# A change to a kernel

A Trainium2 kernel in raw Bass. Each change is traced through the code before it is run; then its result is given, and at the end why.

## The inputs

From the reference program:

~~~python
D_MODEL = 2048
BATCH = 1
SEQ = 256
DEPTH = 2
F32 = jnp.float32
ALPHA = (2.0 * DEPTH) ** 0.25
BETA = (8.0 * DEPTH) ** -0.25
RWKV_HEAD_DIM = 64
RWKV_DIM = D_MODEL // 2
RWKV_HEADS = RWKV_DIM // RWKV_HEAD_DIM
DECAY_LORA = 96
ICL_LORA = 96
GATE_LORA = 256
W_DECAY_SCALE = 0.606531
RWKV_GN_EPS = 64e-5
RWKV_SHIFT_COLS = 3 * RWKV_DIM + DECAY_LORA + ICL_LORA + GATE_LORA
GLA_HEADS = 4
GLA_VDIM = D_MODEL // 2
GLA_KDIM = GLA_VDIM // 2
GLA_DK = GLA_KDIM // GLA_HEADS
GLA_DV = GLA_VDIM // GLA_HEADS
GLA_GATE_LORA = 16
GLA_GATE_NORMALIZER = 16.0
GLA_CHUNK = 64
AB_IN = RWKV_SHIFT_COLS + 2 * GLA_KDIM + GLA_VDIM + GLA_GATE_LORA + GLA_VDIM
AB_OUT = RWKV_DIM + GLA_VDIM
DIFF_HEAD_DIM = 64
DIFF_V_DIM = 2 * DIFF_HEAD_DIM
DIFF_HEADS = D_MODEL // DIFF_V_DIM
DIFF_Q_DIM = DIFF_HEADS * 2 * DIFF_HEAD_DIM
DIFF_VDIM_TOT = DIFF_HEADS * DIFF_V_DIM
Q_BLOCK = 128
ROPE_THETA = 10000.0
D_FF = -(-(8 * D_MODEL) // (3 * 256)) * 256
N_EVEN = (DEPTH + 1) // 2
~~~

The reference program's inputs, by name, type and shape:

~~~text
x: float32 [1, 256, 2048]
c: float32 [1, 2048]
ada_w: float32 [2, 2, 2048, 6144]
ada_b: float32 [2, 2, 6144]
ln_g: float32 [2, 2, 2048]
ln_b: float32 [2, 2, 2048]
ffn_w_in: float32 [2, 2048, 11264]
ffn_w_out: float32 [2, 5632, 2048]
ab_w_in: float32 [1, 2048, 6608]
ab_w_out: float32 [1, 2048, 2048]
rwkv_mu: float32 [1, 3520]
rwkv_w0: float32 [1, 2, 1024]
rwkv_w_up: float32 [1, 2, 96, 1024]
rwkv_a0: float32 [1, 1024]
rwkv_a_up: float32 [1, 96, 1024]
rwkv_g_up: float32 [1, 256, 1024]
rwkv_k_k: float32 [1, 1024]
rwkv_k_a: float32 [1, 1024]
rwkv_r_k: float32 [1, 16, 64]
rwkv_gn_g: float32 [1, 1024]
rwkv_gn_b: float32 [1, 1024]
gla_gate_up: float32 [1, 2, 16, 512]
gla_gate_b: float32 [1, 2, 512]
gla_norm_g: float32 [1, 256]
diff_w_in: float32 [1, 2048, 6144]
diff_w_out: float32 [1, 2048, 2048]
diff_lambda: float32 [1, 4, 64]
diff_subln_g: float32 [1, 128]
~~~

## The kernel

This version passes the check below. Parts that the changes do not touch are left out, as marked.

~~~python
from contextlib import ExitStack
import numpy as np
import concourse.bass as bass
from concourse import mybir
ALU = mybir.AluOpType
ACT = mybir.ActivationFunctionType
F32 = mybir.dt.float32
F32R = mybir.dt.float32r
AX_X = mybir.AxisListType.X
P = 128
D = 2048
SEQ = 256
NT = SEQ // P
KT = D // P
W = 512
# ... lines 16 to 19 left out
RW = D // 2
PAIRS = RW // P
LORA = 96
GATE = 256
Z_WD = 3 * RW
# ... lines 25 to 27 left out
GH = 4
DK = 128
DV = 256
Z_K = Z_Q + GH * DK
Z_V = Z_K + GH * DK
Z_GG = Z_V + GH * DV
GLORA = 16
Z_OG = Z_GG + GLORA
Z = Z_OG + GH * DV
ABC = -(-Z // W)
CH = 64
NCH = SEQ // CH
NU = 2 * NCH
LEVELS = 6
# ... lines 42 to 45 left out
EPS = 1e-5
# ... lines 47 to 49 left out
T_GB, T_NG, T_SUB, T_C = 220, 228, 230, 231
T_ADA = 247
T_N = T_ADA + 192
TABS = (0, 128, 247, 343, 439)
C_ID, C_ONES, C_HEADS, C_SCORE, C_GLA, C_LEVEL, C_RESET, C_COS, C_SIN = (
# ... lines 55 to 66 left out
    same = p[:, None] // CH == p[None, :] // CH
# ... lines 68 to 86 left out
def build_trunk(nc, x_in, c_in, ada_w, ada_b, ln_g, ln_b, ffn_w_in, ffn_w_out, ab_w_in, ab_w_out,
# ... lines 88 to 90 left out
    with ExitStack() as ctx:
        def sb(name, shape, dt=F32, stack=ctx):
            return stack.enter_context(nc.sbuf_tensor("s_" + name, shape, dt))
        def sem(name):
            return ctx.enter_context(nc.semaphore(name))
        cst = sb("cst", [P, C_N])
        tab = sb("tab", [P, T_N])
# ... lines 98 to 102 left out
        small = sb("small", [P, 96])
# ... lines 104 to 109 left out
        xf = xt[:].rearrange("p a d -> p (a d)").rearrange("p (k t) -> p k t", t=SEQ)
# ... lines 111 to 126 left out
        r2 = ExitStack()
# ... lines 128 to 133 left out
        r2 = ExitStack()
        rows = sb("rows", [P, 4, P], stack=r2)
        r2.close()
        r2 = ExitStack()
# ... lines 138 to 169 left out
        R_dec = sb("R_dec", [P, 3, NCH, 2], stack=r2)
        r2.close()
# ... lines 172 to 189 stand in the diff
        A_pT = adawf[:, 2048:2560].rearrange("p (k t) -> p k t", t=SEQ)
        A_qkT = adawf[:, 2560:3584].rearrange("p (b j t) -> p b j t", b=2, t=SEQ)
        A_sq = adawf[:, 3584:3840].rearrange("p (i n) -> p i n", n=P)
# ... lines 193 to 201 stand in the diff
        R_up = rawf[:, 6 * NU * P:6 * NU * P + 5 * P].rearrange("p (a n) -> p a n", n=P)
        R_lora = rawf[:, 6 * NU * P + 5 * P:6 * NU * P + 5 * P + 4 * SEQ].rearrange("p (j t) -> p j t", t=SEQ)
        R_AB = [xf[:, 8 + 4 * b:12 + 4 * b].rearrange("p k (u s n) -> p (k u) s n", s=2, n=CH) for b in range(2)]
# ... lines 205 to 208 left out
        pa = ctx.enter_context(nc.psum_tensor("pa", [P, 2, W], F32))
        pb = ctx.enter_context(nc.psum_tensor("pb", [P, 2, W], F32))
        py = ctx.enter_context(nc.psum_tensor("py", [P, 2, W], F32))
        pt = ctx.enter_context(nc.psum_tensor("pt", [P, 2, W], F32))
# ... lines 213 to 221 stand in the diff
        level_masks = cst[:, C_LEVEL:C_LEVEL + 2 * LEVELS * CH].rearrange("p (d l n) -> p d l n", d=2, l=LEVELS)
        eye2 = cst[:, C_I2:C_I2 + CH]
        def level_mask(lv):
            return level_masks[:, :, lv].unsqueeze(2).to_broadcast((P, 2, NCH, CH))
# ... lines 226 to 269 left out
        v_turned = sem("v_turned")
        uv_ready = sem("uv_ready")
# ... lines 272 to 283 left out
        g_ready = sem("g_ready")
        ab_turned = sem("ab_turned")
        abt_ready = sem("abt_ready")
        q_done = sem("q_done")
        qc_ready = sem("qc_ready")
        first_ready = sem("first_ready")
        bonus_out = sem("bonus_out")
        vc_ready = sem("vc_ready")
        v_done = sem("v_done")
        w_done = sem("w_done")
        wc_ready = sem("wc_ready")
        tail_done = sem("tail_done")
# ... lines 296 to 300 left out
        gg_ready = sem("gg_ready")
        og_ready = sem("og_ready")
        gla_in = sem("gla_in")
        head_done = sem("head_done")
        g_logit = sem("g_logit")
        g_turned = sem("g_turned")
        g_qk = sem("g_qk")
# ... lines 308 to 310 left out
        g_logs = sem("g_logs")
        g_exps = sem("g_exps")
        g_prod = sem("g_prod")
# ... lines 314 to 316 left out
        g_attm = sem("g_attm")
        g_kv = sem("g_kv")
        g_states = sem("g_states")
        g_o = sem("g_o")
        g_sq = sem("g_sq")
        g_var = sem("g_var")
        g_rstd = sem("g_rstd")
        g_on = sem("g_on")
        g_oT = sem("g_oT")
        split_hi = sem("split_hi")
        split_lo = sem("split_lo")
# ... lines 328 to 370 left out
        s_ready = sem("s_ready")
        y_done = sem("y_done")
        y_ready = sem("y_ready")
# ... lines 374 to 384 left out
        def high(act, c, s, width=W):
            act.wait_ge(raw_in[s], c * 16 + (16 * FIRST_JOBS + 16))
            act.wait_ge(unit_done, c * 4 + s + 1)
            act.activation(wh[:, s % 2, :, 0:width], raw[:, s, :, 0:width], ACT.Copy).then_inc(hi_done, 1)
        def low(dve, c, s, width=W):
            dve.wait_ge(hi_done, c * 4 + s + 1)
            dve.tensor_tensor(wl[:, s % 2, :, 0:width], raw[:, s, :, 0:width],
                              wh[:, s % 2, :, 0:width].bitcast(F32), ALU.subtract).then_inc(lo_done, 1)
# ... lines 393 to 426 left out
        def part_cols(pe, g, bank=None):
# ... lines 428 to 435 left out
        def part_store(dve, g, bank=None):
# ... lines 437 to 449 left out
        def cond_store(dve, j, bank=None):
# ... lines 451 to 454 left out
        def multiply(pe, c, s, lhs, bank, width=W, start=True, stop=True, tile0=None, k0=None,
                     free=None):
# ... lines 457 to 472 left out
        def project(pe, c, n, lhs, done, free, bank, width=W, call=None, between=None, ready=None):
# ... lines 474 to 535 left out
        def gate_pe(pe, n, g, bank, late=False):
# ... lines 537 to 610 left out
        def out_sp(sp, c0, wv, first=0):
# ... lines 612 to 614 left out
        def out_act(act, c0, n0, n, ahead=0):
            end_load(act, n)
            for q in range(4):
                for s in range(4):
                    if q or s >= ahead:
                        high(act, c0 + q, s)
                    if q and s == 0:
# ... lines 622 to 624 left out
                        act.activation(ysum[:, 1, (q - 1) * W:q * W], pa[:, 1], ACT.Copy).then_inc(pa_free, 1)
# ... lines 626 to 628 left out
            act.wait_ge(pa_done, n0 + 4)
            act.activation(ysum[:, 0, 3 * W:], pa[:, 0], ACT.Copy).then_inc(pa_free, 1)
            act.wait_ge(unit_done, (c0 + 4) * 4 + 2)
            act.activation(ysum[:, 1, 3 * W:], pa[:, 1], ACT.Copy).then_inc(pa_free, 1)
        def out_dve(dve, c0, n0, n, ahead=0):
            for q in range(4):
                for s in range(4):
                    if q or s >= ahead:
                        low(dve, c0 + q, s)
                    if q and s == 2:
                        if n == 0:
                            dve.wait_ge(x_in_sem, 32)
                        dve.wait_ge(pa_free, 2 + 2 * (n0 + q))
# ... lines 642 to 652 stand in the diff
                x = qkv[:, i, at:at + D // 2].rearrange("p (n c f) -> p n c f", c=2, f=32)
                x1, x2 = x[:, :, 0], x[:, :, 1]
                t1, t2 = A_tmp[:, 0], A_tmp[:, 1]
                def wave(at):
# ... lines 657 to 923 left out
        def _(pool):
# ... lines 925 to 932 left out
            for c in range(PAIRS):
# ... lines 934 to 936 left out
                pool.tensor_tensor(small[:, 24:28], small[:, 16:20], half_neg.to_broadcast((P, NCH)),
# ... lines 938 to 943 stand in the diff
            for h in range(GH):
# ... lines 945 to 973 left out
        def _(act):
# ... lines 975 to 1066 left out
            def turned_ab(t, part):
                act.wait_ge(ab_turned, 2 * t + part + 1)
                bank = (P2, P3)[part]
                act.activation(R_AT[:, t % 2, part * NCH:(part + 1) * NCH].rearrange("p u s n -> p (u s n)"), bank,
                               ACT.Copy).then_inc(abt_ready, 1)
            def turned_v(t):
                act.wait_ge(v_turned, t + 1)
                act.activation(R_VV[:, t % 2].rearrange("p c n -> p (c n)"), P1[:, 0:SEQ], ACT.Copy).then_inc(uv_ready, 1)
            def level_v(t, lv):
                act.wait_ge(v_done, 5 * t + lv + 1)
                act.activation(flat(R_V), L2, ACT.Copy).then_inc(vc_ready, 1)
            def level_w(t, lv):
                act.wait_ge(w_done, 5 * t + lv)
                act.activation(flat(R_WF if lv == LEVELS - 1 else R_W), L3, ACT.Copy).then_inc(wc_ready, 1)
            def chain_x(c, i):
                act.wait_ge(x_done, 4 * c + i + 1)
                act.activation(flat(R_X), C1[:, 0:2 * CH], ACT.Copy).then_inc(xs_ready, 1)
            def chain_u(c, i):
                act.wait_ge(u_done, 4 * c + i + 1)
                act.activation(R_U[:, i:NU - i:NU - 1 - 2 * i], C1[:, 2 * CH:4 * CH].rearrange("p (d n) -> p d n", n=CH),
                               ACT.Copy, scale=-1.0).then_inc(u_ready, 1)
            def output(c):
                act.wait_ge(y_done, c + 1)
                if c:
                    act.wait_ge(ybd_ready, c)
# ... lines 1092 to 1098 stand in the diff
                act.activation(b, b, ACT.Exp, scale=-1.0)
            def gla_ln(pair):
                b = L_b[:, 2 * pair:2 * pair + 2]
                act.activation(b, b, ACT.Ln, bias=1.0).then_inc(g_soft, 1)
            def gla_qk(h):
# ... lines 1104 to 1158 stand in the diff
                    chain_x(c, 1)
                if lev:
# ... lines 1161 to 1207 stand in the diff
                    level_v(n, 0)
# ... lines 1209 to 1235 stand in the diff
            high(act, C_FFN0, 0)
            high(act, C_FFN0, 1)
# ... lines 1238 to 1247 left out
            def turned_qk(h):
# ... lines 1249 to 1251 left out
                act.activation(A_qkT[:, h % 2].rearrange("p j t -> p (j t)"), pt[:, 0], ACT.Copy).then_inc(at_T, 1)
            def exps(h):
# ... lines 1254 to 1256 left out
                for c in range(2):
                    for i in range(NT):
                        m = 2 * c + i
                        act.activation(A_p[:, h % 2, c, i], at_scores_bank(h, c)[:, i * SEQ:(i + 1) * SEQ], ACT.Exp,
                                       scale=0.125, bias=A_s[:, h % 4, 4 + m:5 + m],
                                       accum_out=A_s[:, h % 4, 8 + m:9 + m])
# ... lines 1263 to 1268 left out
            def squares(h):
                act.wait_ge(at_o, h + 1)
                for i in range(NT):
                    act.activation(A_sq[:, i], at_out_bank(h)[:, i * P:(i + 1) * P], ACT.Square,
                                   scale=A_s[:, h % 4, 12 + i:13 + i], accum_out=A_s[:, h % 4, 20 + i:21 + i])
                act.drain().then_inc(at_sq, 1)
            def split_high(m):
                act.wait_ge(at_scaled, 2 * m + 2)
                act.activation(hth[:, 2 * m:2 * m + 2], A_t2[:, m % 2], ACT.Copy).then_inc(at_hi, 1)
# ... lines 1278 to 1298 left out
        def _(dve):
# ... lines 1300 to 1421 left out
            def level_q(t, lv):
                dve.wait_ge(q_done, 5 * t + lv)
                dve.tensor_tensor(R_Q[:].rearrange("p (d c) n -> p d c n", d=2), by_chunk(L1), level_mask(lv),
                                  ALU.mult).then_inc(qc_ready, 1)
            def state(c, i):
# ... lines 1427 to 1437 left out
            def moments(c):
# ... lines 1439 to 1445 left out
                dve.tensor_scalar(small[:, 16:20], R_mv[:, :, 1], GN_EPS, None, ALU.add).then_inc(ys_var, 1)
            def normed(c):
                dve.wait_ge(ys_rstd, c + 1)
                for k in range(NCH):
                    ins = dve.tensor_scalar(R_yn[:, k], R_y[:, k], R_mv[:, k, 0:1], small[:, 24 + k:25 + k],
                                            ALU.subtract, ALU.mult)
                ins.then_inc(ybd_ready, 1)
            def finish(c):
                dve.wait_ge(yt_done, c + 1)
                dve.scalar_tensor_tensor(R_bonus[:, c % 3], P3[:, SEQ:W], tab[:, T_GNG + c:T_GNG + c + 1], R_bonus[:, c % 3],
                                         ALU.mult, ALU.add)
                dve.drain()
                dve.scalar_tensor_tensor(xf[:, c], R_bonus[:, c % 3], tab[:, T_GNB + c:T_GNB + c + 1], R_g[:, c % 4],
                                         ALU.add, ALU.mult).then_inc(tail_done, 1)
# ... lines 1460 to 1466 stand in the diff
                ins = dve.scalar_tensor_tensor(L_b[:, h], L_x[:, h], -1.0, L_x[:, h], ALU.mult, ALU.max)
                dve.drain()
                if h % 2:
                    ins.then_inc(g_x, 1)
                    x = L_x[:, h - 1:h + 1]
                    dve.tensor_scalar(x, x, 0.0, 1.0 / 16, ALU.min, ALU.mult)
            def logs(pair):
# ... lines 1474 to 1478 left out
                for h in range(2):
                    dve.tensor_tensor_scan(b[:, h, 0], reset, x[:, h, 0], 0.0, ALU.mult, ALU.add)
                    ins = dve.tensor_tensor_scan(b[:, h, 1][:, ::-1], reset, x[:, h, 1][:, ::-1], 0.0, ALU.mult, ALU.add)
                ins.then_inc(g_logs, 1)
            def prods(h):
# ... lines 1484 to 1497 stand in the diff
                    mask = cst[:, C_GLA + d * P:C_GLA + (d + 1) * P].unsqueeze(1).to_broadcast((P, NT, P))
                    ins = dve.scalar_tensor_tensor(L_att[:, h % 2, d],
                                                   G_att[:, d * SEQ:(d + 1) * SEQ].rearrange("p (i n) -> p i n", n=P), 3e38,
                                                   mask, ALU.min, ALU.mult)
                ins.then_inc(g_attm, 1)
            def states(h):
                dve.wait_ge(g_kv, h + 1)
                if h:
                    dve.wait_ge(g_o, h)
                for i in range(NCH - 1):
                    for d in range(2):
                        c = i if d == 0 else NCH - 1 - i
                        end = c * CH + (CH - 1 if d == 0 else 0)
# ... lines 1511 to 1517 left out
                dve.drain().then_inc(g_states, 1)
            def gated(h):
                dve.wait_ge(g_rstd, h + 1)
                if h == 0:
# ... lines 1522 to 1536 stand in the diff
                                  hth[:, 2 * g:2 * g + 2].bitcast(F32), ALU.subtract).then_inc(split_lo, 1)
# ... lines 1538 to 1581 stand in the diff
                    unit_keys(n)
                    factors(n)
                if lev:
                    level_q(t, 5)
                if front:
                    masked(n, 0)
                    masked(n, 1)
                    first(n)
                if lev:
                    cond_step(dve, 32 + 2 * t)
# ... lines 1592 to 1624 stand in the diff
            ffn_dve(dve, C_FFN0, 0, 0, 1, 48)
            end_dve(dve, 1, C_DIFF)
# ... lines 1627 to 1654 left out
            def split_low(m):
                dve.wait_ge(at_hi, m + 1)
                dve.tensor_tensor(htl[:, 2 * m:2 * m + 2], A_t2[:, m % 2], hth[:, 2 * m:2 * m + 2].bitcast(F32),
                                  ALU.subtract).then_inc(at_done, 1)
# ... lines 1659 to 1665 left out
            def normed(h):
                dve.wait_ge(at_rstd, h + 1)
                for i in range(NT):
                    ins = dve.tensor_scalar(A_on[:, h // 2 % 2, i, h % 2 * P:h % 2 * P + P],
                                            at_out_bank(h)[:, i * P:(i + 1) * P], A_s[:, h % 4, 18 + i:19 + i], None, ALU.mult)
                ins.then_inc(at_on, 1)
# ... lines 1672 to 1708 left out
        def _(pe):
# ... lines 1710 to 1818 left out
            def turn_v(t):
                pe.wait_ge(g_ready, 4 * t + 4)
                for k in range(NCH):
                    mm = two(unit(P1, k), R_v[:, t % 2, k * CH:(k + 1) * CH], eye2, start=(k == 0))
                mm.then_inc(v_turned, 1)
# ... lines 1824 to 1834 left out
            def level_q(t, lv):
                pe.wait_ge(vc_ready, 5 * t + lv)
                for u in range(NU):
                    mm = two(unit(L1, u), R_GA[:, t % 3, u, 0:CH], R_V[:, u], start=(u == 0))
                mm.then_inc(q_done, 1)
            def level_v(t, lv):
                pe.wait_ge(qc_ready, 5 * t + lv)
                if lv > 1:
                    pe.wait_ge(wc_ready, 5 * t + lv - 1)
                for u in range(NU):
                    mm = two(unit(L2, u), R_W[:, u], R_Q[:, u])
                mm.then_inc(v_done, 1)
            def level_w(t, lv):
                pe.wait_ge(qc_ready, 5 * t + lv)
                if lv > 1:
                    pe.wait_ge(wc_ready, 5 * t + lv - 1)
                for u in range(NU):
                    mm = two(unit(L3, u), R_Q[:, u], R_W[:, u])
                mm.then_inc(w_done, 1)
# ... lines 1854 to 1868 left out
            def chain_u(c, i):
                if i == 0:
                    pe.wait_ge(wc_ready, 5 * c + 5)
                pe.wait_ge(xs_ready, 4 * c + i + 1)
                for d, k, u in chunks(i):
                    mm = two(unit(C1, 2 + d), R_WF[:, u], R_X[:, d], start=(d == 0))
                mm.then_inc(u_done, 1)
            def chain_s(c, i):
# ... lines 1877 to 1884 left out
            def outputs(c):
# ... lines 1886 to 1893 left out
                mm.then_inc(y_done, 1)
            def bonus(n):
                pe.wait_ge(q_ready, n + 1)
                if n > 1:
# ... lines 1898 to 1980 stand in the diff
                    for i in range(NT):
# ... lines 1982 to 2015 stand in the diff
                if chain:
# ... lines 2017 to 2083 stand in the diff
            turn_pe(pe, 1)
            ffn_pe(pe, C_FFN0, 0, 0, 1, 48)
            turn_pe(pe, 2)
            project(pe, C_DIFF, 17 + FG, (hth, htl), pa_done, pa_free, pa, call=2)
# ... lines 2088 to 2093 left out
            pe.matmul(pb[:, 1, 0:1], ones[0:1, :], A_lam[0:1, 261:262], start=True, stop=True).then_inc(lam_mm, 1)
# ... lines 2095 to 2103 left out
            def scores(h):
# ... lines 2105 to 2171 left out
~~~

## The check

Each version is built for the chip and then run in the instruction-level simulator with its race detector on. The run must end, and the outputs must be finite and agree with the reference within bounds. A version can fail by a data race, a semaphore race, a deadlock, NaN or inf, wrong values, a read of memory that it has not written, or a refusal by the build. The simulator fills memory that was never written with NaN and refuses most reads of bytes that still belong to an earlier tile.

## Change 1, to the kernel above

~~~diff
--- before.py
+++ after.py
@@ -172,18 +172,12 @@
         r2 = ExitStack()
         L_up = sb("L_up", [P, 2, GH * DK], stack=r2)
         L_gg = sb("L_gg", [P, SEQ], stack=r2)
-        L_x = sb("L_x", [P, GH, 2, SEQ], stack=r2)
-        L_b = sb("L_b", [P, GH, 2, SEQ], stack=r2)
-        L_qk = sb("L_qk", [P, 2, 2, SEQ], stack=r2)
-        L_pad = sb("L_pad", [P, 1792], stack=r2)
+        L_pad = sb("L_pad", [P, 768], stack=r2)
         L_qb = sb("L_qb", [P, 2, 2, SEQ], stack=r2)
-        L_kb = sb("L_kb", [P, 2, 2, SEQ], stack=r2)
-        L_kd = sb("L_kd", [P, 2, 2, SEQ], stack=r2)
+        L_pad2 = sb("L_pad2", [P, 264], stack=r2)
+        L_qk = sb("L_qk", [P, GH, 2, SEQ], stack=r2)
+        L_pad3 = sb("L_pad3", [P, 760], stack=r2)
         L_kdt = sb("L_kdt", [P, 2, 2, NT, P], stack=r2)
-        L_att = sb("L_att", [P, 2, 2, NT, P], stack=r2)
-        L_S = sb("L_S", [P, 2, NCH - 1, DV], stack=r2)
-        L_o = sb("L_o", [P, 2, NT, DV], stack=r2)
-        L_sq = sb("L_sq", [P, NT, DV], stack=r2)
         r2.close()
         adawf = adaw[:].rearrange("p s d -> p (s d)")
         A_p = adawf[:, 0:2048].rearrange("p (b c i k) -> p b c i k", b=2, c=2, i=NT)
@@ -193,9 +187,17 @@
         A_s = adawf[:, 3840:3936].rearrange("p (b m) -> p b m", b=4)
         A_on = wide[:, 0:1024].rearrange("p (b i n) -> p b i n", b=2, i=NT)
         A_t2 = wide[:, 1024:2048].rearrange("p (b h t) -> p b h t", b=2, h=2)
+        L_x = z[:, 0, 0:GH * 2 * SEQ].rearrange("p (h d t) -> p h d t", d=2, t=SEQ)
+        L_b = z[:, 1, 0:GH * 2 * SEQ].rearrange("p (h d t) -> p h d t", d=2, t=SEQ)
+        L_kb = z[:, 0, GH * 2 * SEQ:Z_WD].rearrange("p (b d t) -> p b d t", b=2, t=SEQ)
+        L_kd = z[:, 1, GH * 2 * SEQ:Z_WD].rearrange("p (b d t) -> p b d t", b=2, t=SEQ)
+        L_att = adawf[:, 0:1024].rearrange("p (b d i n) -> p b d i n", b=2, d=2, n=P)
+        L_S = adawf[:, 1024:2560].rearrange("p (d c n) -> p d c n", d=2, n=DV)
+        L_o = adawf[:, 2560:3584].rearrange("p (b i n) -> p b i n", b=2, n=DV)
+        L_sq = adawf[:, 3584:4096].rearrange("p (i n) -> p i n", n=DV)
         A_lam = hold[:, NT * 3 * D:NT * 3 * D + 4 * 64 + 8]
         A_tmp = htmp[:].rearrange("p a b t -> p (a b t)").rearrange("p (m n f) -> p m n f", m=2, f=32)
-        L_e1, L_e2, L_e3 = L_x[:, 0:2], L_x[:, 2], L_x[:, 3]
+        L_e1, L_e3 = L_x[:, 0:2], L_x[:, 2:4]
         rawf = raw[:].rearrange("p a k w -> p (a k w)")
         R_KR = rawf[:, 0:3 * NU * P].rearrange("p (b u n) -> p b u n", b=3, n=P)
         R_GA = rawf[:, 3 * NU * P:6 * NU * P].rearrange("p (b u n) -> p b u n", b=3, n=P)
@@ -213,9 +215,10 @@
         L1, L2, L3 = py[:, 0], pt[:, 0], pa[:, 0]
         C1, C2 = pb[:, 0], pb[:, 1]
         P1, P2, P3 = py[:, 1], pt[:, 1], pa[:, 1]
-        G_gate, G_qk, G_att, G_kdt, G_out, G_turn = (pt[:, 0], pa[:, 0]), pt[:, 0], py[:, 0], pa[:, 0], pa[:, 1], pt[:, 1]
-        G_kv = {(0, 0): pb[:, 0, 0:DV], (0, 2): pb[:, 0, DV:2 * DV], (0, 1): pb[:, 1, 0:DV], (1, 3): pb[:, 1, DV:2 * DV],
-                (1, 2): py[:, 1, 0:DV], (1, 1): pa[:, 0, 0:DV]}
+        G_gate, G_qk = (P2, P1, P3, P2), (L2, L1, L2, P2)
+        G_att, G_kdt, G_out, G_turn = py[:, 0], pa[:, 0], (py[:, 1], pb[:, 0]), pb[:, 1]
+        G_kv = {(0, 0): pt[:, 0, 0:DV], (0, 2): pt[:, 0, DV:2 * DV], (0, 1): pt[:, 1, 0:DV], (1, 3): pt[:, 1, DV:2 * DV],
+                (1, 2): pa[:, 0, DV:2 * DV], (1, 1): pa[:, 0, 0:DV]}
         ident = cst[:, C_ID:C_ID + P]
         ones = cst[:, C_ONES:C_ONES + P]
         heads1 = cst[:, C_HEADS:C_HEADS + P]
@@ -642,11 +645,17 @@
                         end_block(dve, n, q - 1)
             dve.wait_ge(pa_free, 2 + 2 * (n0 + 4))
             end_block(dve, n, 3)
-        def out_pe(pe, c0, n0, n, ready=None):
+        def out_pe(pe, c0, n0, n, ready=None, last=None):
+            def between(q, s):
+                if last is not None and q == 0 and s == 0:
+                    last()
+                if last is not None and q == 0 and s == 2:
+                    pe.wait_ge(head_done, GH)
+                if 0 <= 4 * q + s - 1 < 4:
+                    gate_pe(pe, n, 4 * q + s - 1, pb[:, (s - 1) % 2])
             for q in range(4):
                 project(pe, c0 + q, n0 + q, (hth, htl), pa_done, pa_free, pa, ready=None if q else ready,
-                        between=lambda s, q=q: gate_pe(pe, n, 4 * q + s - 1, pb[:, (s - 1) % 2])
-                        if 0 <= 4 * q + s - 1 < 4 else None)
+                        between=lambda s, q=q: between(q, s))
         def rotate(pool, j, half):
             for i in range(NT):
                 at = j * D + half * (D // 2)
@@ -938,6 +947,8 @@
                                    ALU.pow).then_inc(ys_rstd, 1)
             def gla_norm(h):
                 pool.wait_ge(g_sq, h + 1)
+                if h:
+                    pool.wait_ge(g_on, h)
                 pool.tensor_scalar(small[:, 28:30], small[:, 28:30], 1.0 / DV, EPS, ALU.mult, ALU.add)
                 pool.drain()
                 pool.tensor_tensor(small[:, 32:34], small[:, 28:30], half_neg.to_broadcast((P, NT)), ALU.pow).then_inc(g_rstd, 1)
@@ -1092,7 +1103,7 @@
                 act.activation(flat(R_y), C1[:, SEQ:W], ACT.Copy).then_inc(y_ready, 1)
             def gla_gate_act():
                 act.wait_ge(gg_turned, 1)
-                act.activation(L_gg[0:GLORA], G_att[0:GLORA, 0:SEQ], ACT.Copy).then_inc(gg_ready, 1)
+                act.activation(L_gg[0:GLORA], P1[0:GLORA, 0:SEQ], ACT.Copy).then_inc(gg_ready, 1)
             def gla_exp(pair):
                 act.wait_ge(g_x, pair + 1)
                 b = L_b[:, 2 * pair:2 * pair + 2]
@@ -1104,55 +1115,71 @@
                 act.wait_ge(g_turned, h + 1)
                 if h == 0:
                     act.wait_ge(ab_ready, PAIRS)
+                act.activation(L_qk[:, h].rearrange("p j t -> p (j t)"), G_qk[h], ACT.Copy).then_inc(g_qk, 1)
+            def gla_exps(h):
+                act.wait_ge(g_logs, h // 2 + 1)
+                if h < 2:
+                    act.wait_ge(g_logs, 2)
                 if h >= 2:
                     act.wait_ge(g_prod, h - 1)
-                act.activation(L_qk[:, h % 2].rearrange("p j t -> p (j t)"), G_qk, ACT.Copy).then_inc(g_qk, 1)
-            def gla_exps(h):
-                act.wait_ge(g_logs, 2)
-                if h:
-                    act.wait_ge(g_prod, h)
-                if h >= 2:
                     act.wait_ge(g_states, h - 1)
                 act.activation(L_e1[:, h % 2], L_b[:, h], ACT.Exp)
-                act.activation(L_e2, L_b[:, h], ACT.Exp, scale=-1.0)
                 for d in range(2):
                     for c in range(NCH):
                         end = c * CH + (CH - 1 if d == 0 else 0)
-                        ins = act.activation(L_e3[:, d, c * CH:(c + 1) * CH], L_b[:, h, d, c * CH:(c + 1) * CH], ACT.Exp,
-                                             scale=-1.0, bias=L_b[:, h, d, end:end + 1])
-                ins.then_inc(g_exps, 1)
+                        act.activation(L_e3[:, h % 2, d, c * CH:(c + 1) * CH], L_b[:, h, d, c * CH:(c + 1) * CH], ACT.Exp,
+                                       scale=-1.0, bias=L_b[:, h, d, end:end + 1])
+                act.drain()
+                act.activation(L_b[:, h], L_b[:, h], ACT.Exp, scale=-1.0).then_inc(g_exps, 1)
             def gla_kdt(h):
                 act.wait_ge(g_kdt_done, h + 1)
                 act.activation(L_kdt[:, h % 2].rearrange("p d i n -> p (d i n)"), G_kdt, ACT.Copy).then_inc(g_kdt, 1)
             def gla_squares(h):
                 act.wait_ge(g_o, h + 1)
-                if h == 0:
-                    act.wait_ge(tail_done, PAIRS)
+                if h:
+                    act.wait_ge(g_rstd, h)
                 for i in range(NT):
-                    act.activation(L_sq[:, i], G_out[:, i * DV:(i + 1) * DV], ACT.Square, accum_out=small[:, 28 + i:29 + i])
+                    act.activation(L_sq[:, i], G_out[h % 2][:, i * DV:(i + 1) * DV], ACT.Square,
+                                   accum_out=small[:, 28 + i:29 + i])
                 act.drain().then_inc(g_sq, 1)
+            def gla_head(h):
+                act.wait_ge(g_oT, h + 1)
+                for j in range(2):
+                    ins = act.activation(xf[:, 8 + 2 * h + j], G_turn[:, j * SEQ:(j + 1) * SEQ], ACT.Identity,
+                                         scale=tab[:, T_NG + j:T_NG + j + 1])
+                ins.then_inc(head_done, 1)
             def split_high(g):
                 if g >= 4:
                     act.wait_ge(head_done, g - 3)
+                elif g == 0:
+                    act.wait_ge(tail_done, PAIRS)
                 act.activation(hth[:, 2 * g:2 * g + 2], xf[:, 2 * g:2 * g + 2], ACT.Copy).then_inc(split_hi, 1)
+            def out_gate(i):
+                act.activation(z[:, i, Z_OG:Z], z[:, i, Z_OG:Z], ACT.Silu).then_inc(og_ready, 1)
             load_up(0)
             for t in range(-2, PAIRS + 1):
                 c, n, m = t - 1, t + 1, t + 2
                 lev, chain, front = 0 <= t < PAIRS, 0 <= c < PAIRS, 0 <= n < PAIRS
                 if chain:
                     chain_x(c, 0)
+                if t == PAIRS - 1:
+                    gla_gate_act()
                 if lev:
                     level_v(t, 1)
                 if t == PAIRS:
-                    gla_gate_act()
+                    gla_qk(2)
                 if chain:
                     chain_u(c, 0)
+                if t == PAIRS:
+                    gla_qk(3)
                 if front:
                     rates(n)
                     if m < PAIRS:
                         load_up(m)
                 if lev:
                     level_w(t, 1)
+                if t == PAIRS - 1:
+                    out_gate(0)
                 if front:
                     square(n)
                 if chain:
@@ -1161,47 +1188,60 @@
                     level_v(t, 2)
                 if chain:
                     chain_u(c, 1)
+                if t == PAIRS - 1:
+                    out_gate(1)
+                if t == PAIRS:
+                    gla_exps(0)
                 if lev:
                     level_w(t, 2)
+                if t == PAIRS - 1:
+                    gla_exp(0)
                 if front:
                     norm_ln(n)
                 if chain:
                     chain_x(c, 2)
                 if lev:
                     level_v(t, 3)
-                if t == PAIRS:
-                    gla_exp(0)
                 if chain:
                     chain_u(c, 2)
                 if front:
                     norm_exp(n)
                 if lev:
                     level_w(t, 3)
+                if t == PAIRS - 1:
+                    gla_exp(1)
                 if front:
                     exps(n)
                 if chain:
                     chain_x(c, 3)
-                if lev:
+                if lev and t < PAIRS - 1:
                     turned_ab(t, 0)
+                if lev:
                     level_v(t, 4)
-                if t == PAIRS:
-                    gla_exp(1)
                 if chain:
                     chain_u(c, 3)
-                if lev:
+                if lev and t < PAIRS - 1:
                     turned_ab(t, 1)
+                if lev:
                     level_w(t, 4)
+                if t == PAIRS - 1:
+                    turned_ab(t, 0)
+                if lev:
                     turned_v(t)
+                if t == PAIRS - 1:
+                    turned_ab(t, 1)
+                if lev:
                     level_w(t, 5)
-                if t == PAIRS:
-                    act.drain()
+                if t == PAIRS - 1:
+                    gla_qk(0)
+                    gla_qk(1)
                     gla_ln(0)
                     gla_ln(1)
+                if t == PAIRS:
+                    gla_kdt(0)
+                    gla_exps(1)
                 if chain:
                     output(c)
-                if t == PAIRS - 1:
-                    for i in range(NT):
-                        act.activation(z[:, i, Z_OG:Z], z[:, i, Z_OG:Z], ACT.Silu).then_inc(og_ready, 1)
                 if m < PAIRS:
                     z_copy(m)
                 if front:
@@ -1209,27 +1249,25 @@
                 if m < PAIRS:
                     z_own(m)
                     decays(m)
-            gla_qk(0)
-            gla_exps(0)
-            gla_qk(1)
-            gla_exps(1)
             for h in range(GH):
+                gla_squares(h)
+                if h + 1 < GH:
+                    gla_kdt(h + 1)
+                if h + 2 < GH:
+                    gla_exps(h + 2)
                 if h:
-                    gla_squares(h - 1)
-                gla_kdt(h)
-                if h + 2 < GH:
-                    gla_qk(h + 2)
-                    gla_exps(h + 2)
-            act.wait_ge(g_o, GH)
-            split_high(0)
-            split_high(1)
-            gla_squares(GH - 1)
-            high(act, 13, 0)
-            split_high(2)
-            split_high(3)
+                    gla_head(h - 1)
+                if h < 2:
+                    split_high(2 * h)
+                    split_high(2 * h + 1)
+                if h == 2:
+                    split_high(4)
+                    high(act, 13, 0)
+            split_high(5)
+            split_high(6)
             high(act, 13, 1)
-            for g in range(4, 8):
-                split_high(g)
+            gla_head(GH - 1)
+            split_high(7)
             act.wait_ge(split_lo, 8)
             act.dma_start(xt[:], x_in[0].rearrange("(i p) d -> p i d", p=P)).then_inc(x_in_sem, 16)
             out_act(act, 13, 13, 0, ahead=2)
@@ -1460,7 +1498,7 @@
             def logits(h):
                 dve.wait_ge(g_gate, h + 1)
                 for d in range(2):
-                    ins = dve.tensor_scalar(L_x[:, h, d], G_gate[h % 2][:, d * SEQ:(d + 1) * SEQ],
+                    ins = dve.tensor_scalar(L_x[:, h, d], G_gate[h][:, d * SEQ:(d + 1) * SEQ],
                                             tab[:, T_GB + d * GH + h:T_GB + d * GH + h + 1], None, ALU.add)
                 ins.then_inc(g_logit, 1)
                 dve.drain()
@@ -1484,14 +1522,14 @@
                 dve.wait_ge(g_qk, h + 1)
                 dve.wait_ge(g_exps, h + 1)
                 if h == 0:
-                    dve.wait_ge(y_done, PAIRS)
+                    dve.wait_ge(v_turned, PAIRS)
                 if h >= 2:
                     dve.wait_ge(g_o, h - 1)
-                q2 = L_qk[:, h % 2, 0:1].to_broadcast((P, 2, SEQ))
-                k2 = L_qk[:, h % 2, 1:2].to_broadcast((P, 2, SEQ))
+                q2 = L_qk[:, h, 0:1].to_broadcast((P, 2, SEQ))
+                k2 = L_qk[:, h, 1:2].to_broadcast((P, 2, SEQ))
                 dve.scalar_tensor_tensor(L_qb[:, h % 2], q2, float(DK) ** -0.5, L_e1[:, h % 2], ALU.mult, ALU.mult)
-                dve.tensor_tensor(L_kb[:, h % 2], k2, L_e2, ALU.mult)
-                dve.tensor_tensor(L_kd[:, h % 2], k2, L_e3, ALU.mult).then_inc(g_prod, 1)
+                dve.tensor_tensor(L_kb[:, h % 2], k2, L_b[:, h], ALU.mult)
+                dve.tensor_tensor(L_kd[:, h % 2], k2, L_e3[:, h % 2], ALU.mult).then_inc(g_prod, 1)
             def attended(h):
                 dve.wait_ge(g_att, h + 1)
                 for d in range(2):
@@ -1522,15 +1560,9 @@
                     dve.wait_ge(og_ready, 2)
                 for i in range(NT):
                     at = Z_OG + h * DV
-                    ins = dve.scalar_tensor_tensor(L_o[:, h % 2, i], G_out[:, i * DV:(i + 1) * DV], small[:, 32 + i:33 + i],
+                    ins = dve.scalar_tensor_tensor(L_o[:, h % 2, i], G_out[h % 2][:, i * DV:(i + 1) * DV], small[:, 32 + i:33 + i],
                                                    z[:, i, at:at + DV], ALU.mult, ALU.mult)
                 ins.then_inc(g_on, 1)
-            def head_out(h):
-                dve.wait_ge(g_oT, h + 1)
-                for j in range(2):
-                    ins = dve.tensor_scalar(xf[:, 8 + 2 * h + j], G_turn[:, j * SEQ:(j + 1) * SEQ],
-                                            tab[:, T_NG + j:T_NG + j + 1], None, ALU.mult)
-                ins.then_inc(head_done, 1)
             def split_low(g):
                 dve.wait_ge(split_hi, g + 1)
                 dve.tensor_tensor(htl[:, 2 * g:2 * g + 2], xf[:, 2 * g:2 * g + 2],
@@ -1538,44 +1570,51 @@
             for t in range(-2, PAIRS + 2):
                 c, n, p = t - 1, t + 1, t - 2
                 lev, chain, front, tail = 0 <= t < PAIRS, 0 <= c < PAIRS, 0 <= n < PAIRS, 0 <= p < PAIRS
+                gla = t == PAIRS - 1
+                if t > PAIRS:
+                    break
                 if t == PAIRS:
-                    dve.wait_ge(v_turned, PAIRS)
+                    logs(0)
+                if lev:
+                    level_q(t, 1)
+                if gla:
+                    normed(p)
                     logits(0)
-                if t == PAIRS + 1:
-                    prods(0)
-                if lev:
-                    level_q(t, 1)
                 if front:
                     shifts(n)
                     mix(n)
                 if chain:
                     state(c, 0)
-                if t == PAIRS:
+                if tail and not gla:
+                    normed(p)
+                if lev:
+                    level_q(t, 2)
+                if gla:
                     logits(1)
-                if tail:
-                    normed(p)
-                if lev:
-                    level_q(t, 2)
+                    logits(2)
+                    logits(3)
+                    state(c, 1)
                 if front:
                     sums(n)
                     clamp(n)
                 if tail:
                     finish(p)
-                if lev:
+                if lev and not gla:
                     masked(t, 2)
-                if chain:
+                if chain and not gla:
                     state(c, 1)
                 if t == PAIRS:
-                    logits(2)
+                    logs(1)
                 if lev:
                     level_q(t, 3)
+                if gla:
+                    masked(t, 2)
+                if lev:
                     masked(t, 3)
                 if front:
                     keys(n)
                 if chain:
                     state(c, 2)
-                if t == PAIRS:
-                    logits(3)
                 if lev:
                     level_q(t, 4)
                 if front:
@@ -1592,33 +1631,34 @@
                 if front:
                     bonus(n)
                 if t == PAIRS:
-                    logs(0)
+                    prods(0)
+                    attended(0)
+                    prods(1)
                 if chain:
                     moments(c)
                 if lev:
                     cond_step(dve, 33 + 2 * t)
-                if t == PAIRS:
-                    logs(1)
-            attended(0)
-            prods(1)
-            states(0)
-            for h in range(1, GH):
-                attended(h)
-                gated(h - 1)
+            for h in range(GH):
+                states(h)
+                if h == 0:
+                    normed(PAIRS - 1)
                 if h + 1 < GH:
-                    prods(h + 1)
-                states(h)
-                head_out(h - 1)
-            split_low(0)
-            split_low(1)
-            low(dve, 13, 0)
-            gated(GH - 1)
-            split_low(2)
-            split_low(3)
-            head_out(GH - 1)
+                    attended(h + 1)
+                if h == 0:
+                    finish(PAIRS - 1)
+                if h + 2 < GH:
+                    prods(h + 2)
+                gated(h)
+                if h < 2:
+                    split_low(2 * h)
+                    split_low(2 * h + 1)
+                if h == 2:
+                    split_low(4)
+                    low(dve, 13, 0)
+            split_low(5)
+            split_low(6)
             low(dve, 13, 1)
-            for g in range(4, 8):
-                split_low(g)
+            split_low(7)
             out_dve(dve, 13, 13, 0, ahead=2)
             end_dve(dve, 0, C_FFN0)
             turn_dve(dve, 1)
@@ -1898,83 +1938,94 @@
                     pe.wait_ge(s_ready, 3 * (n - 1))
                 pe.matmul(C2[:, SEQ:W], heads1, R_rkr[:], start=True, stop=True).then_inc(bonus_done, 1)
             def gla_low():
-                pe.wait_ge(qc_ready, 5 * PAIRS)
+                pe.wait_ge(uv_ready, PAIRS - 1)
                 for i in range(NT):
-                    mm = pe.transpose(G_att[0:GLORA, i * P:(i + 1) * P], z[:, i, Z_GG:Z_OG], ident)
+                    mm = pe.transpose(P1[0:GLORA, i * P:(i + 1) * P], z[:, i, Z_GG:Z_OG], ident)
                 mm.then_inc(gg_turned, 1)
             def gla_gate(h):
                 if h == 0:
                     pe.wait_ge(gg_ready, 1)
                     pe.wait_ge(gla_in, 16)
-                    pe.wait_ge(vc_ready, 5 * PAIRS)
-                    pe.wait_ge(wc_ready, 5 * PAIRS)
-                if h >= 2:
-                    pe.wait_ge(g_logit, h - 1)
+                    pe.wait_ge(g_ready, 4 * PAIRS - 3)
+                elif h == 2:
+                    pe.wait_ge(g_ready, 4 * PAIRS - 2)
+                elif h == 3:
+                    pe.wait_ge(g_logit, 1)
                 for d in range(2):
-                    mm = pe.matmul(G_gate[h % 2][:, d * SEQ:(d + 1) * SEQ], L_up[0:GLORA, d, h * DK:(h + 1) * DK],
+                    mm = pe.matmul(G_gate[h][:, d * SEQ:(d + 1) * SEQ], L_up[0:GLORA, d, h * DK:(h + 1) * DK],
                                    L_gg[0:GLORA], start=True, stop=True)
                 mm.then_inc(g_gate, 1)
             def gla_turn(h):
                 if h == 0:
-                    pe.wait_ge(g_logit, 3)
+                    pe.wait_ge(vc_ready, 5 * PAIRS)
+                elif h == 1:
+                    pe.wait_ge(qc_ready, 5 * PAIRS)
+                elif h == 2:
+                    pe.wait_ge(g_qk, 1)
                 else:
-                    pe.wait_ge(g_qk, h)
+                    pe.wait_ge(abt_ready, 2 * PAIRS - 1)
                 for j in range(2):
                     for i in range(NT):
                         at = Z_Q + (j * GH + h) * DK
-                        mm = pe.transpose(G_qk[:, j * SEQ + i * P:j * SEQ + (i + 1) * P], z[:, i, at:at + DK], ident)
+                        mm = pe.transpose(G_qk[h][:, j * SEQ + i * P:j * SEQ + (i + 1) * P], z[:, i, at:at + DK], ident)
                 mm.then_inc(g_turned, 1)
             def gla_scores(h):
                 pe.wait_ge(g_prod, h + 1)
+                if h:
+                    pe.wait_ge(g_attm, h)
+                else:
+                    pe.wait_ge(g_qk, 2)
                 for d in range(2):
                     for i in range(NT):
                         ts_ = slice(i * P, (i + 1) * P)
                         mm = pe.matmul(G_att[:, (d * NT + i) * P:(d * NT + i + 1) * P], L_kb[:, h % 2, d, ts_],
                                        L_qb[:, h % 2, d, ts_], start=True, stop=True)
                 mm.then_inc(g_att, 1)
-                if h == 0:
-                    pe.wait_ge(g_logit, GH)
+            def gla_turn_k(h):
+                if h:
+                    pe.wait_ge(g_states, h)
+                else:
+                    pe.wait_ge(wc_ready, 5 * PAIRS)
                 for d in range(2):
                     for i in range(NT):
                         mm = pe.transpose(G_kdt[:, (d * NT + i) * P:(d * NT + i + 1) * P],
                                           L_kd[:, h % 2, d, i * P:(i + 1) * P], ident)
                 mm.then_inc(g_kdt_done, 1)
             def gla_kv(h):
+                if h == 0:
+                    pe.wait_ge(g_qk, GH)
                 pe.wait_ge(g_kdt, h + 1)
-                if h == 0:
-                    pe.wait_ge(y_ready, PAIRS)
-                    pe.wait_ge(s_ready, 3 * PAIRS)
-                    pe.wait_ge(uv_ready, PAIRS)
-                else:
-                    pe.wait_ge(g_states, h)
                 for (d, c), bank in G_kv.items():
                     r = slice(c % 2 * CH, c % 2 * CH + CH)
                     at = Z_V + h * DV
                     mm = pe.matmul(bank, L_kdt[r, h % 2, d, c // 2], z[r, c // 2, at:at + DV], start=True, stop=True)
                 mm.then_inc(g_kv, 1)
-            def gla_out(h):
+            def gla_inner(h):
                 pe.wait_ge(g_attm, h + 1)
                 if h == 0:
-                    pe.wait_ge(tail_done, PAIRS)
+                    pe.wait_ge(uv_ready, PAIRS)
+                elif h == 1:
+                    pe.wait_ge(y_ready, PAIRS)
                 else:
-                    pe.wait_ge(g_on, h)
+                    pe.wait_ge(g_on, h - 1)
                 at = Z_V + h * DV
                 for i in range(NT):
                     for d in range(2):
-                        pe.matmul(G_out[:, i * DV:(i + 1) * DV], L_att[:, h % 2, d, i], z[:, i, at:at + DV],
+                        pe.matmul(G_out[h % 2][:, i * DV:(i + 1) * DV], L_att[:, h % 2, d, i], z[:, i, at:at + DV],
                                   start=(i == 0 and d == 0), stop=True, skip_group_check=True)
+            def gla_cross(h):
                 pe.wait_ge(g_states, h + 1)
                 for d in range(2):
                     for i in range(1, NCH):
                         c = i if d == 0 else NCH - 1 - i
-                        mm = pe.matmul(G_out[c % 2 * CH:c % 2 * CH + CH, c // 2 * DV:c // 2 * DV + DV],
+                        mm = pe.matmul(G_out[h % 2][c % 2 * CH:c % 2 * CH + CH, c // 2 * DV:c // 2 * DV + DV],
                                        L_qb[:, h % 2, d, c * CH:(c + 1) * CH], L_S[:, d, i - 1], start=False, stop=True,
                                        skip_group_check=True)
                 mm.then_inc(g_o, 1)
             def gla_turn_out(h):
                 pe.wait_ge(g_on, h + 1)
                 if h == 0:
-                    pe.wait_ge(abt_ready, 2 * PAIRS)
+                    pe.wait_ge(s_ready, 3 * PAIRS)
                 else:
                     pe.wait_ge(head_done, h)
                 for j in range(2):
@@ -1982,34 +2033,41 @@
                         mm = pe.transpose(G_turn[:, j * SEQ + i * P:j * SEQ + (i + 1) * P],
                                           L_o[:, h % 2, i, j * P:(j + 1) * P], ident)
                 mm.then_inc(g_oT, 1)
-            for t in range(-2, PAIRS + 2):
+            for t in range(-2, PAIRS + 1):
+                gla = t == PAIRS - 1
                 c, n, m = t - 1, t + 1, t + 2
                 lev, chain, front = 0 <= t < PAIRS, 0 <= c < PAIRS, 0 <= n < PAIRS
                 if lev:
                     level_q(t, 1)
                 if chain:
                     chain_x(c, 0)
+                if gla:
+                    gla_low()
                 if t == PAIRS:
-                    gla_low()
+                    gla_turn(2)
                 if front:
                     up_rates(n)
                 if lev:
                     level_v(t, 1)
                 if chain:
                     chain_u(c, 0)
+                if t == PAIRS:
+                    gla_turn(3)
                 if lev:
                     level_w(t, 1)
-                if t == PAIRS:
+                if gla:
                     gla_gate(0)
                     gla_gate(1)
+                    gla_gate(2)
                 if chain:
                     chain_s(c, 0)
-                if lev:
+                if lev and not gla:
                     scores(t, 2)
+                if lev:
                     level_q(t, 2)
                 if chain:
                     chain_x(c, 1)
-                if n >= 0:
+                if n >= 0 and not gla:
                     head_sums(n, t - 2)
                 if lev:
                     level_v(t, 2)
@@ -2017,67 +2075,88 @@
                     chain_u(c, 1)
                 if lev:
                     level_w(t, 2)
+                if gla:
+                    gla_gate(3)
+                    pe.wait_ge(g_logit, 3)
+                    head_sums(n, t - 2)
+                if chain:
+                    chain_s(c, 1)
+                if lev and not gla:
+                    scores(t, 3)
+                if lev:
+                    level_q(t, 3)
+                if chain:
+                    chain_x(c, 2)
+                if lev and not gla:
+                    turn_ab(t, 0)
+                if lev:
+                    level_v(t, 3)
+                if chain:
+                    chain_u(c, 2)
+                if lev:
+                    level_w(t, 3)
+                if gla:
+                    pe.wait_ge(g_logit, GH)
+                    scores(t, 2)
+                    scores(t, 3)
+                if chain:
+                    chain_s(c, 2)
+                if lev and not gla:
+                    turn_ab(t, 1)
+                if lev:
+                    level_q(t, 4)
+                if chain:
+                    chain_x(c, 3)
+                if lev and not gla:
+                    turn_v(t)
+                if lev:
+                    level_v(t, 4)
+                if chain:
+                    chain_u(c, 3)
                 if t == PAIRS:
-                    gla_gate(2)
-                if chain:
-                    chain_s(c, 1)
-                if lev:
-                    scores(t, 3)
-                    level_q(t, 3)
-                if chain:
-                    chain_x(c, 2)
-                if lev:
+                    gla_scores(0)
+                    gla_turn_k(0)
+                if lev:
+                    level_w(t, 4)
+                if gla:
                     turn_ab(t, 0)
-                    level_v(t, 3)
-                if chain:
-                    chain_u(c, 2)
-                if lev:
-                    level_w(t, 3)
-                if t == PAIRS:
-                    gla_gate(3)
-                if chain:
-                    chain_s(c, 2)
-                if lev:
+                    turn_v(t)
                     turn_ab(t, 1)
-                    level_q(t, 4)
-                if chain:
-                    chain_x(c, 3)
-                if lev:
-                    turn_v(t)
-                    level_v(t, 4)
-                if t == PAIRS:
-                    gla_turn(0)
-                if chain:
-                    chain_u(c, 3)
-                if lev:
-                    level_w(t, 4)
+                if lev:
                     level_q(t, 5)
                 if front:
                     scores(n, 0)
                     scores(n, 1)
                 if lev:
                     level_w(t, 5)
+                if gla:
+                    gla_turn(0)
+                    gla_turn(1)
                 if chain:
                     outputs(c)
                 if front:
                     bonus(n)
-                if t == PAIRS:
-                    gla_turn(1)
                 if m < PAIRS:
                     z_turn(m)
                     up_decays(m)
                 if front:
                     first(n)
+            gla_kv(0)
             for h in range(GH):
-                gla_scores(h)
+                gla_inner(h)
+                if h + 1 < GH:
+                    gla_scores(h + 1)
+                if h == 0:
+                    head_sums(PAIRS + 2, PAIRS - 1)
+                gla_cross(h)
+                if h + 1 < GH:
+                    gla_turn_k(h + 1)
                 if h:
                     gla_turn_out(h - 1)
-                gla_kv(h)
-                if h + 2 < GH:
-                    gla_turn(h + 2)
-                gla_out(h)
-            gla_turn_out(GH - 1)
-            out_pe(pe, 13, 13, 0, ready=split_lo)
+                if h + 1 < GH:
+                    gla_kv(h + 1)
+            pe.wait_ge(tail_done, PAIRS)
+            out_pe(pe, 13, 13, 0, ready=split_lo, last=lambda: gla_turn_out(GH - 1))
             part_cols(pe, 2)
             pe.sem_inc(pb_free, 2)
             pe.sem_inc(py_free, 2)
~~~

### Trace

1. The hunks in order.
 - L layout: L_up 0-1024, L_gg 1024-1280, pad to 2048, L_qb 2048-3072, pad2 to 3336, L_qk (now four heads) 3336-5384, pad3 to 6144, L_kdt 6144-8192.
 - Views: L_x, L_b, L_kb and L_kd go into z columns 0:3072. L_att, L_S, L_o and L_sq go into adawf 0:4096. L_e3 becomes two slots.
 - Banks: G_gate=(pt1,py1,pa1,pt1), G_qk=(pt0,py0,pt0,pt1), G_att=py0, G_kdt=pa0, G_out=(py1,pb0), G_turn=pb1, G_kv in pt0, pt1, pa0.
 - out_pe gains `last` and a head_done wait. The pool norm gains g_on.
 - ACT: new gla_exps, gla_head moved from DVE, new order, the drain before gla_ln removed.
 - DVE and PE: the GLA front moves into t=7 and t=8, then a new head loop.

2. View sizes. `L_x` takes GH*2*SEQ = 2048 columns. `L_kb` takes 2048:3072, which is 2*2*256. L_S is 2*3*256 = 1536, hence 1024:2560. L_o is 1024 and L_sq 512, ending at 4096. All rearranges divide evenly.

3. Are z columns 0:3072 dead when logits(0) writes them at t=7? The last z_turn and z_copy have m=7, t=5. logits(0) waits for g_gate, which PE raises after that z_turn. PE waited for gg_ready, which ACT raised after z_copy(7) and z_own(7). The last DVE shifts(7) stand at t=6 on the writing queue. q, k and v of GLA lie above Z_WD. The view is free.

4. Does adawf still serve cond_step? The last DVE calls in the pair loop are 46 and 47 at t=7. The first L_att write is attended(0) at t=8, behind its wait for g_att, which PE raises after g_prod 1 from prods(0), issued after both calls. ACT's L_sq write waits for g_o, behind DVE's states. The load lines and cond_step body are left out.

5. Gate banks at t=7. gla_low writes P1 after `uv_ready, PAIRS - 1`, so turned_v(6) has read it. gate(1) reuses P1 after gg_ready, the copy. gate(0) on P2 waits for g_ready 29, gate(2) on P3 for 30, and gate(3) on P2 for g_logit 1. head_sums waits for g_logit 3 before P3; scores(7,2) waits for 4. The bank assignment in scores is left out, but these counts fit masks 0 and 1 being its readers.

6. Does t=7 close a cycle? PE issues gates 0 to 2, chain_s0, level_q2, chain_x1, level_v2, chain_u1, level_w2, gate 3. DVE issues level_q1, normed(5), logits(0), state0, level_q2, logits 1 to 3, state1, finish(5). Gate 3 needs only logits(0), whose gate 0 is already issued. logits(3) needs gate 3, before which PE needs level_q2 from DVE, issued before logits(3). ACT runs gla_gate_act after chain_x0, and PE gave both their inputs. ACT's gla_exp(0) needs logits(1), and no chain_x2 copy stands ahead of that need. No cycle.

7. The removed `act.drain()`: can gla_ln read L_b before gla_exp has written it? gla_exp(1) precedes chain_x(6,3), which raises xs_ready. PE's chain_u(6,3) waits for that, and ACT's chain_u(6,3) waits for u_done before reaching gla_ln. The Trainium skill's PSUM page calls the ScalarE queue strict FIFO; an engine semaphore round trip now stands where the drain stood. Closed by that wait.

8. QK banks. turn(0) on L2 waits for vc_ready 40; turn(1) on L1 for qc_ready 40; turn(2) on L2 for g_qk 1; turn(3) on P2 for abt_ready 15. ACT does turned_ab(7,0) before part 1, so count 15 is exactly that copy. scores(0) on L1 waits for g_qk 2. turn_k(0) on L3 waits for wc_ready 40. kv(0) waits for g_qk 4, freeing pt0 and pt1, and g_kdt 1, freeing pa0.

9. Does t=8 deadlock? ACT's gla_exps(0) stands after chain_u(7,1) and waits for g_logs 2. DVE's logs(1) stands after state(7,1), which needs chain_s(7,1), fed by that chain_u. DVE's prods(0) then meets g_exps 1; PE scores(0) and turn_k(0); ACT kdt(0), exps(1), output(7); DVE prods(1), moments(7). PE's outputs(7) follows turn_k(0). Each wait has an earlier producer.

10. Overwritten inputs in gla_exps. For h=0, L_e1 lands on L_x[0] and L_e3 on L_x[2]; both logs are awaited. exps(2) reuses slot 0 after g_prod 1, exps(3) slot 1 after g_prod 2. L_b is replaced after `act.drain()`, so the L_e3 reads have ended. prods reads L_b[h] after g_exps.

11. Head loop, slots.
 - G_out: inner(0) waits uv_ready 8, inner(1) y_ready 8 on pb0, inner(2) g_on 1, inner(3) g_on 2.
 - L_att: attended(2) follows states(1), whose g_kv 2 follows inner(0). attended(3) has g_kv 3 after inner(1).
 - L_o: gated(2) needs g_o 3, and cross(2) follows turn_out(0). gated(3) needs cross(3), after turn_out(1).
 - L_qb, L_kb, L_kd: prods(2) waits g_o 1, prods(3) g_o 2.
 - L_kdt: kdt(2) waits turn_k(2), issued after kv(1), past kv(0).
 - pa0: turn_k(h) waits g_states h, so both kv halves are read.
 - small[28:30] waits g_rstd, small[32:34] g_on.

12. Tail of pair 7. normed(7) precedes attended(1) on DVE. PE's head_sums(10,7) stands after scores(1), which needs prods(1) and attended(0). The dropped t=9 trip carried only head_sums, normed and finish for p=7 outside GLA work; each is replaced once.

13. Exit. split_high(4..7) wait for head_done 1..4, so ACT's own gla_head writes have completed before it reads them. turn_out(3) comes at s=0 after g_on 4, so pb0 has no reader when gate_pe takes it at s=1. pb1 waits for head_done 4 at s=2. Project on pa follows tail_done 8 and g_states 4. split(0) and split(1) do not need head 3, so nothing circles.

14. L_qk and L_kdt now stand over R buffers at earlier times, guarded by ab_ready 8 and by g_kdt_done. L_qb is guarded by v_turned 8. hth and htl are written before heads 2 and 3 end. The R offsets and the place of hth are left out. The padding of 264 and 760 words, and the L end at exactly 8192, keep every L tensor below the old L_qb start. Nothing printed shows a clash.

15. Weighing: no certain fault appears. A residual data race over unseen R or hth offsets ranks first among risks, a hang in reordered waits second. The riskiest printed access is the early reuse of pt1 by gla_turn(3), closed by `pe.wait_ge(abt_ready, 2 * PAIRS - 1)`. The forecast is a pass.

Verdict before the run: it passes the check (chance of passing: 73 in 100).

### Result

The version failed with a data race.

~~~text
PsumBankConflict: PSUM bank conflict (core 0): PE WRITE(pa) and the earlier PE WRITE(pa) both use PSUM bank 0, partitions 0-31, and nothing orders them: the earlier instruction is PE instruction #5075 and engine PE is only synchronized with PE instructions through #5026. PSUM collision: two Tensor Engine matmuls from different row tiles (stationary operands at SBUF partitions 0 and 64, tiling mode 64x128) write the same PSUM bank quadrant (partitions 0-127 and 0-127) without ordering. The PE array runs different row tiles of one tiling mode concurrently; on trn2 this is NRT error 1004 (PSUM_COLLISION) at 4 or more fp32 columns per matmul and silently wrong sums at 1-2 columns.
Prior Instruction I-11435 :  PE Matmult out=[dt.float32@pa_set+256:[[1024, 128], [1, 256]]] in=[dt.float32@s_z_set+11152:[[13216, 64], [1, 256]], dt.float32@s_L_kdt_set+384:[[1024, 64], [1, 128]]] start_tensor_calc=True stop_tensor_calc=True tile_size=(64, 128) tile_position=(0, 0) 
Current Instruction I-11436 :  PE Matmult out=[dt.float32@pa_set:[[1024, 128], [1, 256]]] in=[dt.float32@s_z_set+850368:[[13216, 64], [1, 256]], dt.float32@s_L_kdt_set+65792:[[1024, 64], [1, 128]]] start_tensor_calc=True stop_tensor_calc=True tile_size=(64, 128) tile_position=(64, 0)  update:S[g_kv]++1
~~~

## Trying a fix

The message names two neighbouring matmuls of `gla_kv`, both on bank 0 of `pa`. I-11435 writes from column 256 with rows 0-63, which is key (1, 2); I-11436 writes from column 0 with rows 64-127, which is key (1, 1) and carries `g_kv`. The change moved (1, 2) from `py[:, 1, 0:DV]` to `pa[:, 0, DV:2 * DV]`. Row tiles follow `c % 2`, so one bank now takes both with nothing between. Recounted, `pt` bank 0 takes c = 0 and 2, and bank 1 takes c = 1 and 3, each a single row tile. Three even and three odd halves need four banks or one ordering. A fourth bank, `pa[:, 1]`, would entangle `head_sums` and `finish`. So the matmul before (1, 1) raises `g_kv`, PE waits for that count, and `states` counts two per head.

~~~diff
--- before.py
+++ after.py
@@ -1540,5 +1540,5 @@
                 ins.then_inc(g_attm, 1)
             def states(h):
-                dve.wait_ge(g_kv, h + 1)
+                dve.wait_ge(g_kv, 2 * h + 2)
                 if h:
                     dve.wait_ge(g_o, h)
@@ -1999,4 +1999,7 @@
                     r = slice(c % 2 * CH, c % 2 * CH + CH)
                     at = Z_V + h * DV
+                    if (d, c) == (1, 1):
+                        mm.then_inc(g_kv, 1)
+                        pe.wait_ge(g_kv, 2 * h + 1)
                     mm = pe.matmul(bank, L_kdt[r, h % 2, d, c // 2], z[r, c // 2, at:at + DV], start=True, stop=True)
                 mm.then_inc(g_kv, 1)
~~~

PE waits for 2h + 1, raised by the (1, 2) matmul already issued, so the wait cannot hang and orders the two row tiles. The last matmul raises 2h + 2, for which `states` waits. The next head's increments follow `g_states`, hence that wait. A left-out reader of `g_kv` would miscount, though none is expected. The larger risk is a fault later in the head loop that the stopped run never reached. Chance of passing: 72 in 100.

The patched version passed the check.

The run confirms that ordering the (1, 2) matmul before (1, 1) removes the collision and that `states` with `2 * h + 2` holds; the patched version was not run on a chip. The patch cures the fault by a real wait. It keeps every bank of the change. The other place to mend is the bank table, with further guards on whichever bank takes one half.

## Why change 1 failed

The deciding rule is in the message and on the Trainium skill's PSUM page: different row tiles of one tiling mode may not write one quadrant of a PSUM bank at once, and the message shows that disjoint columns do not help. Before the change (1, 2) stood in `py[:, 1]` and (1, 1) in `pa[:, 0]`. The banks that did hold two halves paired even with even or odd with odd.

The trace in hindsight. Step 8 left the gap. The waits that it names hold, but it closed kv(0) with "g_kdt 1, freeing pa0", which tests only against the earlier reader of the bank. It assumed that the six matmuls within one `gla_kv` call cannot conflict with each other. Step 11 repeated this with "pa0: turn_k(h) waits g_states h, so both kv halves are read", naming the two halves without asking which input rows write them. Step 1 listed the new banks of `G_kv` but not the parity of c, which `c % 2 * CH` gives in print.

Step 1 also placed L_kdt at 6144-8192, and step 14 put the L end at exactly 8192. Its shape `[P, 2, 2, NT, P]` holds 1024 words per partition, so it ends at 7168. This slip played no part in the failure.

Step 15 therefore weighed wrongly. "No certain fault appears" is false, because the failing version leaves the pair unordered in every head. The `gla_turn(3)` reuse was not the riskiest access. Its other candidates, a race over unseen offsets and a hang, did not show in the patched version's simulator run.

To carry over. When matmul outputs are moved between PSUM banks, list the partition start of each stationary operand beside its bank. Where matmuls from different row tiles of one tiling mode write the same quadrant of one bank with no wait between them, issue order on TensorE does not protect them, even at disjoint columns.
